# A change to a kernel

A Trainium2 kernel in raw Bass. Each change is traced through the code before it is run; then its result is given, and at the end why.

## The inputs

From the reference program:

~~~python
D_MODEL = 1024
BATCH = 1
SEQ = 256
DEPTH = 2
N_META = 16
A_HEADS = 8
A_HEAD_DIM = 64
KV_LATENT = 128
IDX_HEADS = 8
IDX_DIM = 64
TOPK_MAX = 256
Q_BLOCK = 128
R_HEADS = 4
R_QK_DIM = 64
R_V_DIM = 128
R_CHUNK = 128
ROPE_BASE = 10000.0
N_EXPERTS = 64
N_GROUPS = 8
TOP_GROUPS = 4
TOP_K = 8
D_EXPERT = 256
D_SHARED = 256
ROUTE_SCALE = 2.5
MOE_BLOCK = 128
DN_ALPHA = (2 * DEPTH) ** 0.25
DN_BETA = (8 * DEPTH) ** -0.25
EPS = 1e-6
IN_COLS = (A_HEADS * A_HEAD_DIM, KV_LATENT, IDX_HEADS * IDX_DIM, IDX_DIM, IDX_HEADS,
           R_HEADS * R_QK_DIM, R_HEADS * R_QK_DIM, R_HEADS * R_V_DIM, R_HEADS * R_V_DIM)
D_IN = sum(IN_COLS)
SPLIT_POINTS = tuple(int(v) for v in np.cumsum(IN_COLS)[:-1])
V_COL_START = SPLIT_POINTS[6]
V_COL_END = SPLIT_POINTS[7]
MIX_WIDTH = A_HEADS * A_HEAD_DIM + R_HEADS * R_V_DIM
kernel_name = "hymba_dsa_retnet_deepnorm_moe"
_drawn_inputs = setup_inputs
def setup_inputs(seed: int = 0) -> dict:
    key = jax.random.key(seed)
    ks = jax.random.split(key, 24)
    L = DEPTH
    def nrm(k, shape, scale):
        return jax.random.normal(k, shape, jnp.float32) * scale
    x = nrm(ks[0], (BATCH, SEQ, D_MODEL), 1.0)
    meta_tokens = nrm(ks[1], (N_META, D_MODEL), 1.0)
    w_in = nrm(ks[2], (L, D_MODEL, D_IN), D_MODEL ** -0.5)
    w_in = w_in.at[:, :, V_COL_START:V_COL_END].multiply(DN_BETA)
    w_uk = nrm(ks[3], (L, A_HEADS, A_HEAD_DIM, KV_LATENT), KV_LATENT ** -0.5)
    w_uv = nrm(ks[4], (L, A_HEADS, KV_LATENT, A_HEAD_DIM), KV_LATENT ** -0.5 * DN_BETA)
    kv_norm_w = 1.0 + nrm(ks[5], (L, KV_LATENT), 0.02)
    ret_norm_w = 1.0 + nrm(ks[6], (L, R_HEADS * R_V_DIM), 0.02)
    w_o = nrm(ks[7], (L, MIX_WIDTH, D_MODEL), MIX_WIDTH ** -0.5 * DN_BETA)
    ln1_g = 1.0 + nrm(ks[8], (L, D_MODEL), 0.02)
    ln1_b = nrm(ks[9], (L, D_MODEL), 0.02)
    w_router = nrm(ks[10], (L, D_MODEL, N_EXPERTS), D_MODEL ** -0.5)
    router_bias = nrm(ks[11], (L, N_EXPERTS), 0.01)
    w_gate = nrm(ks[12], (L, N_EXPERTS, D_MODEL, D_EXPERT), D_MODEL ** -0.5)
    w_up = nrm(ks[13], (L, N_EXPERTS, D_MODEL, D_EXPERT), D_MODEL ** -0.5)
    w_down = nrm(ks[14], (L, N_EXPERTS, D_EXPERT, D_MODEL), D_EXPERT ** -0.5 * DN_BETA)
    ws_gate = nrm(ks[15], (L, D_MODEL, D_SHARED), D_MODEL ** -0.5)
    ws_up = nrm(ks[16], (L, D_MODEL, D_SHARED), D_MODEL ** -0.5)
    ws_down = nrm(ks[17], (L, D_SHARED, D_MODEL), D_SHARED ** -0.5 * DN_BETA)
    ln2_g = 1.0 + nrm(ks[18], (L, D_MODEL), 0.02)
    ln2_b = nrm(ks[19], (L, D_MODEL), 0.02)
    return {"x": x, "meta_tokens": meta_tokens, "w_in": w_in, "w_uk": w_uk, "w_uv": w_uv,
            "kv_norm_w": kv_norm_w, "ret_norm_w": ret_norm_w, "w_o": w_o,
            "ln1_g": ln1_g, "ln1_b": ln1_b, "w_router": w_router, "router_bias": router_bias,
            "w_gate": w_gate, "w_up": w_up, "w_down": w_down,
            "ws_gate": ws_gate, "ws_up": ws_up, "ws_down": ws_down,
            "ln2_g": ln2_g, "ln2_b": ln2_b}
def setup_inputs(seed=0):
    import zlib
    import numpy as np
    out = dict(_drawn_inputs(seed))
    spreads = {}
    factors = {'kv_norm_w': 8.0, 'ret_norm_w': 3.068}
    for name, (base, spread) in spreads.items():
        noise = np.random.default_rng([zlib.crc32(name.encode()), seed]).standard_normal(out[name].shape)
        drawn = base * np.exp(spread * noise) if base else spread * noise
        out[name] = __import__('jax').numpy.asarray(drawn.astype(out[name].dtype))
    for name, factor in factors.items():
        out[name] = (out[name] * factor).astype(out[name].dtype)
    return out
~~~

## The kernel

This version passes the check below. Parts that the changes do not touch are left out, as marked.

~~~python
from contextlib import ExitStack
import numpy as np
import concourse.bass as bass
from concourse import mybir
F32 = mybir.dt.float32
I32 = mybir.dt.int32
ALU = mybir.AluOpType
ACT = mybir.ActivationFunctionType
AX = mybir.AxisListType.X
D = 1024
SEQ = 256
DEPTH = 2
META = 16
T = META + SEQ
# ... lines 15 to 17 left out
R_HEADS, R_QK, R_V = 4, 64, 128
E, GROUPS, TOP_GROUPS = 64, 8, 4
F = 256
EPS = 1e-6
ALPHA = (2 * DEPTH) ** 0.25
ROUTE_SCALE = 2.5
KC = D // 128
CHUNKS = [(0, 16), (16, 128), (144, 128)]
# ... lines 26 to 29 left out
PAIRS = E // 2
# ... lines 31 to 33 left out
XG = 4 * ROW
FAR = 4096.0
NEG = -1e30
TAKEN = -3e38
# ... lines 38 to 41 left out
QUERIES = [[0, 1, 2], [1, 2]]
FIRST = [0, META]
# ... lines 44 to 62 left out
FILL = [{2: ("qk2", 0, 4), 4: ("qk2", 4, 8), 6: ("qk0", 0, 8), 8: ("g1", 0, 4), 10: ("g1", 4, 8), 12: ("g2", 0, 4),
# ... lines 64 to 72 left out
NORMS = [(0, 0), (0, 1), (1, 0), (1, 1)]
NORM_ORDER = dict(TURN_ORDER)
NORM_ORDER[(1, 1)] = [1, 2]
NORM = dict(zip(NORMS, tally([NORM_ORDER[i] for i in NORMS])))
# ... lines 77 to 81 left out
OUT_BANKS = [(7,), (2, 3), (0, 1)]
SUM_BANKS = [(4,), (0, 1), (2, 3)]
EXTRA_SUMS = [EXTRA * len(row) for row in SUM_ORDER]
SCORED = [3, 5]
# ... lines 86 to 103 left out
def shape_constants():
# ... lines 105 to 109 left out
    for n, (t0, w) in enumerate(CHUNKS):
# ... lines 111 to 114 left out
    ahead = np.arange(T)[None, :] - p[:, None]
# ... lines 116 to 122 left out
    c["tri"] = np.tile((np.arange(8)[None, :] < np.arange(8)[:, None]).reshape(1, 64), (128, 1))
# ... lines 124 to 126 left out
def decoder_kernel(nc, a, out):
    ctx = ExitStack()
    with ctx:
        def sb(name, shape, dt=F32):
            return ctx.enter_context(nc.sbuf_tensor(name, shape, dt))
        def sem(name):
            return ctx.enter_context(nc.semaphore(name))
        def per_layer(name):
            return [sem(f"{name}_{l}") for l in range(DEPTH)]
        bank = [ctx.enter_context(nc.psum_tensor(f"bank{i}", [128, 512], F32)) for i in range(8)]
        ring = sb("ring", [128, 6, 4096])
        const = sb("const", [128, N_CONST])
        ROWS_AT, FEATURES_AT, REGION_AT, REGION = 0, 3 * D, 3 * D + KC * T, 15232
# ... lines 140 to 142 left out
        hT = arena[:, FEATURES_AT:REGION_AT].rearrange("p (k t) -> p k t", k=KC)
# ... lines 144 to 152 left out
        rbias = sb("rbias", [128, E])
# ... lines 154 to 170 left out
        best8 = sb("best8", [128, 8])
# ... lines 172 to 204 left out
        mo = carve([("xg", 2 * XG), ("xgT", 2 * 1024), ("slot7", 2048), ("selg", 2 * T), ("left", T),
                    ("gates", 192), ("logitT", T), ("score", 192),
                    ("biased", 192), ("best2", 192), ("grp", 24),
                    ("gt", 192), ("eq", 192), ("rank", 24), ("picked", 192), ("chosen", 192), ("tmp", 192),
                    ("gsum", 3), ("ginv", 3), ("cmax", 1), ("hid0", 256), ("quads", 256)])
# ... lines 210 to 228 left out
        gates = mo["gates"].rearrange("p (c e) -> p c e", c=3)
        rows3 = {n: mo[n].rearrange("p (c e) -> p c e", c=3)
                 for n in ("score", "biased", "best2", "grp", "rank", "picked", "chosen", "tmp")}
        cube = {n: mo[n].rearrange("p (c g e) -> p c g e", c=3, g=8) for n in ("best2", "gt", "eq", "biased")}
# ... lines 233 to 235 left out
        wsgu = region[:, 2 * XG:2 * XG + 4096].rearrange("p (k n) -> p k n", k=KC)
        rank_i = sb("rank_i", [128, 4 * PAIRS], I32)
# ... lines 238 to 256 left out
        small_moe = sem("small_moe")
# ... lines 258 to 316 left out
        h_ready_tok = sem("h_ready_tok")
# ... lines 318 to 325 left out
        router_copied = sem("router_copied")
        router_done = sem("router_done")
        score_ready = sem("score_ready")
# ... lines 329 to 334 stand in the diff
        quads_ready = per_layer("quads_ready")
        list_turned = per_layer("list_turned")
        ids_ready = per_layer("ids_ready")
        idf_ready = per_layer("idf_ready")
        count_ready = sem("count_ready")
        shared_done = sem("shared_done")
        shared_sig = sem("shared_sig")
# ... lines 342 to 380 left out
        def meta_quads(b, cols, rows=META):
# ... lines 382 to 384 left out
        def _(sp):
            def load_in(l, s, k0=0, k1=KC, arrived=None):
                src = w_in_v[l:l + 1, :, k0:k1, IN_COLS[s][0]:IN_COLS[s][1]].rearrange("l p k n -> (l p) k n")
                sp.dma_start(in_slot(s)[:, k0:k1, :], src).then_inc(arrived or w_in_in[s], 16)
# ... lines 389 to 406 left out
            def load_next_in(l, rounds, skipped=False):
                for s in range(6):
                    used, per = ((gates_used[l - 1], 1), (gu_done[l - 1], 1), (y_done[l - 1], 2))[s % 3]
                    sp.wait_ge(used, per * (rounds * PAIRS + PAIRS - 1 + s // 3))
# ... lines 411 to 430 left out
            for l in range(DEPTH):
# ... lines 432 to 446 left out
                sp.dma_start(wsgu[:, :, 0:F], wsg_v[l:l + 1].rearrange("l p (k n) -> (l p) k n", k=KC)).then_inc(ws_gate_up_in, 16)
                sp.dma_start(wsgu[:, :, F:2 * F], wsu_v[l:l + 1].rearrange("l p (k n) -> (l p) k n", k=KC)).then_inc(ws_gate_up_in, 16)
# ... lines 449 to 454 left out
                sp.wait_ge(h_ready_tok, NORM[(l, 0)][2])
                load_part(l, 2, 2, 0)
                sp.wait_ge(gates_ready, l + 1)
                for n in QUERIES[l]:
                    t0, w = CHUNKS[n]
# ... lines 460 to 466 stand in the diff
                sp.wait_ge(h_stored, (48, 80)[l])
                sp.wait_ge(gathered[0][l], 64)
                load_part(l, 2, 2, 2)
                hold_here(sp, count_ready, l + 1)
                most = sp.value_load(count_i[0:1, 0:1], min_val=0, max_val=T)
                def load_pairs(r):
                    with sp.Fori(1, PAIRS // 3) as i:
                        for group in range(3):
                            for part in range(3):
                                load_part(l, i * 3 + group, group, part, r * PAIRS + i * 3 + group - 2)
                    for p in range(PAIRS - 2, PAIRS):
                        for part in range(3):
                            load_part(l, p, p % 3, part, r * PAIRS + p - 2)
                load_pairs(0)
                with sp.If(most > CAP):
                    with sp.Fori(1, ROUNDS) as r:
                        for p in range(3):
                            for part in range(3):
                                load_part(l, p, p, part, r * PAIRS)
# ... lines 486 to 496 left out
        def _(pe):
            ident = k["ident"]
            mm = pe.matmul
            def turn_h(event, n):
# ... lines 501 to 504 left out
                else:
                    pe.wait_ge(xhat_act, NORM[event][n])
# ... lines 507 to 509 left out
                for half, b in enumerate(TURN_BANKS[event][n]):
                    per = KC if n == 0 else 4
                    for j in range(per):
                        last = pe.transpose(bank[b][:, j * w:(j + 1) * w], rows[:, half * 4 + j, :], ident[0:w, 0:w])
                    last.then_inc(hT_turned, 1)
            def features_ready(event, n):
                if n:
                    pe.wait_ge(hT_act, FEATURE_ACT[event][n])
                pe.wait_ge(hT_dve, FEATURE_DVE[event][n])
# ... lines 519 to 529 stand in the diff
                    for q, o in enumerate(meta_quads(SUM_BANKS[0][0], 256)):
                        last = mm(o, selg[:, u, 0:META], y_sb[:, u, q * 256:(q + 1) * 256], start=False, stop=stop,
                                  skip_group_check=True)
                else:
                    t0, w = CHUNKS[n]
                    last = mm(bank[SUM_BANKS[n][half]][0:w, :], selg[:, u, t0:t0 + w], y_sb[:, u, half * 512:(half + 1) * 512],
                              start=False, stop=stop, skip_group_check=True)
                return last
            def round_(l, r, shared_piece=None):
                def pair(p, u, group, turn, opens=False):
# ... lines 540 to 545 left out
                    for part in range(2):
                        if part == 1:
                            pe.wait_ge(slot_in[base + 1], arrived)
                        w = slot(base + part).rearrange("p e (k f) -> p e k f", k=KC)
                        for kk in range(KC):
                            for e in range(2):
                                last = mm(bank[5][64 * e:64 * e + 64, part * F:(part + 1) * F],
                                          xgT[:, u, kk, 64 * e:64 * e + 64], w[:, e, kk, :],
                                          start=(kk == 0), stop=(kk == KC - 1))
                        last.then_inc((gates_used[l], gu_done[l])[part], 1)
# ... lines 556 to 601 left out
            for l in range(DEPTH):
                before = "start" if l == 0 else (l - 1, 1)
                lo = FIRST[l]
# ... lines 605 to 700 left out
                def logits(m):
# ... lines 702 to 710 left out
                    mm(bank[2 + m % 2][:, 0:KEYS[n]], q, ckvT[:, 0:KEYS[n]], start=True, stop=True).then_inc(logits_done, 1)
# ... lines 712 to 720 left out
                def out_latent(at, group, members):
                    n, cols = jobs[members[0]][0], 128 * len(members)
# ... lines 723 to 740 left out
                for m in range(len(jobs) + 4):
# ... lines 742 to 750 left out
                    if m in FILL[l]:
                        name, k0, k1 = FILL[l][m]
# ... lines 753 to 843 left out
                pe.wait_ge(small_moe, l * 32 + 32)
                wr3 = wr[:, :].rearrange("p (k e) -> p k e", k=KC)
                def router(t0, t1):
                    for kk in range(KC):
                        last = mm(bank[4][0:E, t0:t1], wr3[:, kk, :], hT[:, kk, t0:t1], start=(kk == 0), stop=(kk == KC - 1))
                    last.then_inc(router_sums, 1)
                def turn_scores(ns, part):
                    pe.wait_ge(router_copied, l * 2 + part + 1)
                    for n in ns:
# ... lines 853 to 863 stand in the diff
                                          wsgu[:, kk, q * 128:(q + 1) * 128], start=(kk == 0), stop=(kk == KC - 1))
                    if k1 == KC:
                        last.then_inc(shared_done, 1)
                def turn_hidden(n):
# ... lines 868 to 870 left out
                    for j in range(2):
                        last = pe.transpose(b[:, c0 + j * w:c0 + (j + 1) * w], hidden[n][0:w, j * 128:(j + 1) * 128], ident[0:w, 0:w])
                    last.then_inc(hid_turned, 1)
                if l == 0:
                    features_ready((l, 0), 0)
# ... lines 876 to 902 stand in the diff
                    t0, w = CHUNKS[n]
                    if n == 0:
                        for q, o in enumerate(meta_quads(SUM_BANKS[0][0], 256)):
                            last = mm(o, k["alpha"][0:w, 0:w], h_tok[0:w, 0, q * 256:(q + 1) * 256], start=True, stop=False,
                                      skip_group_check=True)
                    else:
                        for half, b in enumerate(SUM_BANKS[n]):
                            last = mm(bank[b][:, :], k["alpha"], h_tok[:, n, half * 512:(half + 1) * 512], start=True, stop=False,
                                      skip_group_check=True)
                    return last
                def shared_down(n, pieces):
                    t0, w = CHUNKS[n]
                    pe.wait_ge(shared_ready, SHARED[l][n])
                    for at in pieces:
# ... lines 917 to 921 left out
                        for o, c0, cols in parts:
                            last = mm(o, hsT[:, j, t0:t0 + w], wsd[:, j, c0:c0 + cols], start=False, stop=False,
                                      skip_group_check=True)
                    return last
                pe.wait_ge(h_ready_tok, NORM[(l, 0)][2])
# ... lines 927 to 930 left out
                pe.wait_ge(score_ready, SCORED[l])
# ... lines 932 to 943 left out
                pe.wait_ge(shared_ready, SHARED[l][QUERIES[l][0] if l == 0 else 2])
# ... lines 945 to 960 left out
        def _(act):
            def copy(o, i, s):
                act.activation(o, i, ACT.Copy).then_inc(s, 1)
            def rows_to_features(event, n):
# ... lines 965 to 967 left out
                if event == "start":
                    copy(hT[:, 0:4, t0:t0 + w], b[:, 0:4 * w].rearrange("p (k t) -> p k t", k=4), hT_act)
                    return
                l, ph = event
                for kk in range(4):
                    last = act.activation(hT[:, kk, t0:t0 + w], b[:, kk * w:(kk + 1) * w], ACT.Identity,
                                          scale=ln_gT[:, ph, l, kk:kk + 1], bias=ln_bT[:, ph, l, kk:kk + 1])
                last.then_inc(hT_act, 1)
            def normalise(l, ph, n):
                act.wait_ge(ln_shift_ready, NORM[(l, ph)][n])
# ... lines 978 to 982 left out
                elif ph == 0:
                    last = act.activation(xhat[ph][0:w, 0, :], h_tok[0:w, 0, :], ACT.Identity, scale=scale, bias=bias)
                else:
# ... lines 986 to 992 stand in the diff
                    if ph == 1:
                        normalise(l, ph, n)
# ... lines 995 to 1000 stand in the diff
                if order[-1]:
                    rows_to_features((l, ph), order[-1])
            def round_(l, r):
                def two_pairs(i, first=False, final=False):
                    for u in range(2):
# ... lines 1006 to 1009 left out
                        act.activation(mo["sg"], bank[5][:, 0:F], ACT.Sigmoid).then_inc(sig_ready[l], 1)
# ... lines 1011 to 1017 left out
                with act.Fori(1, PAIRS // 2 - 1) as i:
                    two_pairs(i)
                two_pairs(PAIRS // 2 - 1, final=True)
            rows_to_features("start", 1)
            rows_to_features("start", 2)
            for l in range(DEPTH):
                lo = FIRST[l]
# ... lines 1025 to 1049 left out
                if l:
                    act.wait_ge(h_ready_tok, NORM[(l - 1, 1)][0])
# ... lines 1052 to 1113 left out
                def gate_sigmoid(n):
                    w, cols = (CHUNKS[n][1], 4 * R_V) if n else (128, R_V)
# ... lines 1116 to 1118 left out
                    act.activation(sg_tmp[0:w, 0:cols], gate[0:w, n, 0:cols], ACT.Sigmoid).then_inc(gate_sig, 1)
                act.wait_ge(index_added, l * 16 + 16)
                gate_sigmoid(RET_ORDER[l][0])
                for b in range(4):
                    act.wait_ge(out_a_done, l * 4 + b + 1)
                    copy(mixT[b][:, lo:T], bank[OUT_A_BANK[b]][:, 0:T - lo], out_a_ready)
# ... lines 1125 to 1131 left out
                def router_rows(t0, t1, part):
                    act.wait_ge(router_sums, l * 2 + part + 1)
                    copy(mo["logitT"][0:E, t0:t1], bank[4][0:E, t0:t1], router_copied)
                def scores(ns, part):
                    act.wait_ge(router_done, l * 2 + part + 1)
                    act.wait_ge(moe_clear, l + 1)
# ... lines 1138 to 1145 stand in the diff
                act.activation(mo["xg"], const[:, 0:2 * XG], ACT.Copy, scale=0.0).then_inc(rows_clear, 1)
                def shared_gate(n):
                    act.wait_ge(h_ready_tok, NORM[(l, 0)][1])
                    act.wait_ge(shared_done, SHARED[l][n])
                    w = CHUNKS[n][1]
                    if n:
                        act.activation(hidden[n], bank[7 - n][:, 0:F], ACT.Sigmoid).then_inc(shared_sig, 1)
# ... lines 1153 to 1176 left out
        def _(dve):
            steps = [0]
            def step(ins):
                steps[0] += 1
                ins.then_inc(dve_step, 1)
            def after_steps():
                dve.wait_ge(dve_step, steps[0])
# ... lines 1184 to 1206 left out
            def part_stats(l, ph, n, half):
                w = CHUNKS[n][1]
                dve.wait_ge(mix_done if ph == 0 else sums_done, (MIXED if ph == 0 else SUMMED)[l][(n, half)])
                if n == 0:
                    quads = meta_quads((OUT_BANKS if ph == 0 else SUM_BANKS)[0][0], 256)
# ... lines 1212 to 1229 left out
            def close_stats(l, ph, n):
# ... lines 1231 to 1235 left out
                dve.tensor_scalar(ln_var[0:w, n:n + 1], ln_mv[0:w, n, 1:2], EPS, None, ALU.add).then_inc(ln_var_ready, 1)
# ... lines 1237 to 1240 left out
            def shift(l, ph, n):
                w = CHUNKS[n][1]
                dve.wait_ge(ln_rstd_ready, NORM[(l, ph)][n])
# ... lines 1244 to 1249 left out
            def finish(l, ph, n):
                w = CHUNKS[n][1]
                dve.wait_ge(ln_par_in, (2 * l + ph + 1) * 32)
                dve.wait_ge(xhat_act, NORM[(l, ph)][n])
# ... lines 1254 to 1257 left out
                dve.tensor_tensor(h_tok[0:w, n, :], h_tok[0:w, n, :], ln_par[0:w, 1, :], ALU.add).then_inc(h_ready_tok, 1)
# ... lines 1259 to 1290 left out
            def last_norm(l):
                def centre(n):
                    dve.wait_ge(ln_par_in, (2 * l + 2) * 32)
                    for half, b in enumerate(SUM_BANKS[n]):
                        cols = slice(half * 512, (half + 1) * 512)
                        step(dve.scalar_tensor_tensor(xhat[1][:, n, cols], bank[b][:, :], ln_mv[:, n, 0:1], ln_par[:, 0, cols],
                                                      ALU.subtract, ALU.mult))
                def scale(n):
                    dve.wait_ge(ln_rstd_ready, NORM[(l, 1)][n])
                    after_steps()
                    dve.scalar_tensor_tensor(h_tok[:, n, :], xhat[1][:, n, :], ln_rstd[:, n:n + 1], ln_par[:, 1, :],
                                             ALU.mult, ALU.add).then_inc(out_ready, 1)
# ... lines 1303 to 1308 left out
            def make_lists(l, r, j0=0, j1=CAP // 8):
                left = mo["left"][0:64, FIRST[l]:T]
                for j in range(j0, j1):
                    eight = mo["list"][0:64, 8 * j:8 * j + 8]
                    dve.max(eight, left).then_inc(list_step[l], 1)
# ... lines 1314 to 1322 stand in the diff
                    dve.match_replace(left, eight, left, 0.0).then_inc(list_step[l], 1)
                    dve.wait_ge(list_step[l], 2 * j + 2)
            def repeat_lists(l, r):
                dve.wait_ge(list_step[l], r * (CAP // 4) + CAP // 4)
                dve.tensor_copy(mo["quads"][0:64, :].rearrange("p (h q s) -> p h q s", h=2, q=4),
# ... lines 1328 to 1336 stand in the diff
                def turned(q, u, arrived, first=False):
                    dve.wait_ge(gathered[u][l], r * 1024 + arrived * 64)
                    if not first:
                        dve.wait_ge(gu_done[l], r * 32 + q - 1)
# ... lines 1341 to 1344 left out
                def read_gate(q, u):
                    dve.scalar_tensor_tensor(mo["gpair"].rearrange("p (b e) -> p b e", b=4),
                                             xg[:, u, :, bass.ds(QUARTER + q * 2, 2)], 1.0,
                                             k["half"].rearrange("p (b e) -> p b e", b=4), ALU.mult, ALU.mult,
# ... lines 1349 to 1363 left out
                def two_pairs(i, first=False, final=False):
                    for u in range(2):
# ... lines 1366 to 1372 left out
                        dve.tensor_scalar(selg[:, u, lo:T], k["iota_t"][:, lo:T], mo["idf"][:, bass.ds(p, 1)],
                                          mo["gsel"][:, u:u + 1], ALU.is_equal, ALU.mult).then_inc(selg_ready[l], 1)
                        dve.wait_ge(sig_ready[l], r * 32 + p + 1)
                        dve.tensor_tensor(mo["ha"], mo["sg"], bank[5][:, 0:F], ALU.mult).then_inc(ha_ready[l], 1)
# ... lines 1377 to 1380 left out
                        dve.tensor_tensor(mo["h"], mo["ha"], bank[5][:, F:2 * F], ALU.mult).then_inc(h_ready[l], 1)
                        dve.wait_ge(ht_done[l], r * 32 + p + 1)
                        dve.tensor_copy(mo["h2"], bank[7][:, 0:F]).then_inc(ht_ready[l], 1)
# ... lines 1384 to 1392 left out
            for l in range(DEPTH):
                lo = FIRST[l]
# ... lines 1395 to 1399 left out
                dve.tensor_scalar(wi[:, 1:3, :], bank[6][:, 72:216].rearrange("p (c n) -> p c n", c=2)[:, :, 64:72],
                                  I_HEADS ** -0.5, None, ALU.mult).then_inc(wi_ready, 1)
                def proj(name):
                    dve.wait_ge(proj_done, PROJ[l][name])
                    dve.tensor_copy(qiT[:, int(name[-1]), lo:T], bank[PROJ_BANK[name]][:, 0:T - lo]).then_inc(proj_dve, 1)
                dve.wait_ge(ckv_ssq, l * 3 + 3)
                dve.tensor_scalar(ckv_var[:, :], ssq[:, :], 1.0 / LAT, EPS, ALU.mult, ALU.add).then_inc(ckv_var_ready, 1)
# ... lines 1407 to 1409 left out
                for n, (t0, w) in enumerate(CHUNKS):
                    dve.scalar_tensor_tensor(ckv[0:w, n, :], bank[7][0:w, n * 128:(n + 1) * 128], ckv_rstd[0:w, n:n + 1],
                                             kvn_w[0:w, :], ALU.mult, ALU.mult).then_inc(ckv_ready, 1)
# ... lines 1413 to 1415 left out
                def choose(n, first):
                    K = KEYS[n]
                    wk = work[:, 0:K]
                    for h in range(I_HEADS):
# ... lines 1420 to 1422 left out
                        dve.scalar_tensor_tensor(wk, rl[:, m % 2, 0:K], wi[:, n, h:h + 1], causal[n] if h == 0 else wk,
                                                 ALU.mult, ALU.add).then_inc(index_added, 1)
# ... lines 1425 to 1440 left out
                for m in range(len(jobs) + 4):
# ... lines 1442 to 1453 left out
                    if 1 <= m <= len(jobs):
                        dve.wait_ge(exp_done, jb + m)
                        dve.reciprocal(row_inv[:, m - 1:m], row_sum[:, m - 1:m]).then_inc(inv_ready, 1)
# ... lines 1457 to 1478 left out
                def ret_norm(n):
                    b = bank[RET_BANK[n]]
                    dve.wait_ge(ret_out, RET[l][n])
                    for c, rows, cols in ret_parts(n):
                        step(dve.bn_stats(ret_stats[rows, c, :], b[rows, cols]))
                    after_steps()
                    for c, rows, cols in ret_parts(n):
                        step(dve.bn_aggr(ret_mv[rows, c, :], ret_stats[rows, c, :]))
                    after_steps()
                    dve.tensor_scalar(ret_var[:, 4 * n:4 * n + 4], ret_mv[:, 4 * n:4 * n + 4, 1], EPS, None, ALU.add)\
                        .then_inc(ret_var_ready, 1)
                def ret_gate(n):
                    dve.wait_ge(ret_rstd_ready, RET[l][n])
                    for c, rows, cols in ret_parts(n):
                        step(dve.tensor_scalar(o_ret[rows, n, cols], bank[RET_BANK[n]][rows, cols],
                                               ret_mv[rows, c, 0:1], ret_rstd[rows, c:c + 1], ALU.subtract, ALU.mult))
                    dve.wait_ge(gate_ready, RET[l][n])
                    after_steps()
                    o, g_ = (o_ret[:, n, :], gate[:, n, :]) if n else (o_ret[:, 0, 0:R_V], gate[:, 0, 0:R_V])
                    dve.tensor_tensor(o, o, g_, ALU.mult).then_inc(ret_ready, 1)
# ... lines 1499 to 1502 left out
                    ret_norm(0)
                ret_gate(2)
                if l == 0:
# ... lines 1506 to 1561 stand in the diff
                    if n:
                        parts = [(hidden[n], bank[7 - n][:, 0:F], bank[7 - n][:, F:2 * F])]
                    else:
                        parts = [(hidden[0][0:w, q * 128:(q + 1) * 128], bank[7][32 * q:32 * q + w, 256:384],
                                  bank[7][32 * (q + 2):32 * (q + 2) + w, 256:384]) for q in range(2)]
                    for o, g, _ in parts:
                        step(dve.tensor_tensor(o, o, g, ALU.mult))
                    after_steps()
                    for o, _, u in parts:
                        last = dve.tensor_tensor(o, o, u, ALU.mult)
                    last.then_inc(hid_ready, 1)
                dve.wait_ge(chosen_turned, l + 1)
# ... lines 1574 to 1581 stand in the diff
                hold_here(dve, count_ready, l + 1)
                most = dve.value_load(count_i[0:1, 0:1], min_val=0, max_val=T)
                round_(l, 0, False, shared_hidden)
                with dve.If(most > CAP):
# ... lines 1586 to 1593 left out
        def _(pool):
            steps = [0]
            def step(ins):
                steps[0] += 1
                ins.then_inc(pool_step, 1)
            def after_steps():
                pool.wait_ge(pool_step, steps[0])
            step(pool.memset(half_pow[:, :], -0.5))
            after_steps()
# ... lines 1603 to 1607 left out
            def load_moe(l):
                pool.dma_start(wr, a["w_router"][l:l + 1].rearrange("l (p k) e -> (l p) (k e)", k=KC)).then_inc(small_moe, 16)
                pool.dma_start(rbias[:, :], a["router_bias"][l:l + 1, :].partition_broadcast(128)).then_inc(small_moe, 16)
# ... lines 1611 to 1613 left out
            def rstd(l, ph, n):
                w = CHUNKS[n][1]
                pool.wait_ge(ln_var_ready, NORM[(l, ph)][n])
                pool.tensor_tensor(ln_rstd[0:w, n:n + 1], ln_var[0:w, n:n + 1], half_pow[0:w, 0:1], ALU.pow)\
                    .then_inc(ln_rstd_ready, 1)
            def finish(l, n):
                rows = slice(0, CHUNKS[n][1])
                pool.wait_ge(ln_par_in, (2 * l + 1) * 32)
                pool.wait_ge(xhat_act, NORM[(l, 0)][n])
# ... lines 1623 to 1626 left out
                pool.tensor_tensor(h_tok[rows, n, :], h_tok[rows, n, :], ln_par[rows, 1, :], ALU.add).then_inc(h_ready_tok, 1)
# ... lines 1628 to 1649 left out
            pool.dma_start(retn_w0[:, :], a["ret_norm_w"][0:1, :].rearrange("l (h v) -> (l h) v", h=R_HEADS)
                           .unsqueeze(1).to_broadcast([R_HEADS, 32, R_V])).then_inc(retn_w0_in, 16)
            for l in range(DEPTH):
# ... lines 1653 to 1656 left out
                for j, n in enumerate((1, 2, 0)):
# ... lines 1658 to 1669 left out
                    pool.tensor_tensor(x[:, :, 1, :], xa[:, :, 1, :], xb[:, :, 1, :], ALU.add).then_inc(rot_ready, 1)
# ... lines 1671 to 1674 left out
                for n in RET_ORDER[l]:
                    w, cols, weight = (CHUNKS[n][1], 4 * R_V, retn_w) if n else (128, R_V, retn_w0)
                    pool.wait_ge(gate_sig, RET[l][n])
                    pool.tensor_tensor(gate[0:w, n, 0:cols], gate[0:w, n, 0:cols], sg_tmp[0:w, 0:cols], ALU.mult).then_inc(gate_mul, 1)
                    pool.wait_ge(gate_mul, RET[l][n])
                    pool.tensor_tensor(gate[0:w, n, 0:cols], gate[0:w, n, 0:cols], weight[0:w, :], ALU.mult).then_inc(gate_ready, 1)
# ... lines 1681 to 1684 left out
                pool.memset(mo["score"], 0.5).then_inc(moe_clear, 1)
# ... lines 1686 to 1689 left out
                for n in QUERIES[l]:
                    t0, w = CHUNKS[n]
                    pool.wait_ge(h_ready_tok, NORM[(l, 0)][n])
# ... lines 1693 to 1704 left out
                if l + 1 < DEPTH:
                    pool.wait_ge(gates_used[l], PAIRS - 2)
# ... lines 1707 to 1710 left out
                if l + 1 < DEPTH:
                    pool.wait_ge(h_ready_tok, NORM[(l, 1)][0])
# ... lines 1713 to 1732 left out
~~~

## The check

Each version is built for the chip and then run in the instruction-level simulator with its race detector on. The run must end, and the outputs must be finite and agree with the reference within bounds. A version can fail by a data race, a semaphore race, a deadlock, NaN or inf, wrong values, a read of memory that it has not written, or a refusal by the build. The simulator fills memory that was never written with NaN and refuses most reads of bytes that still belong to an earlier tile. The race detector takes semaphore waits and drains, with what follows from them, as order. Queue order serves between TensorE's matmuls and transposes, except in the row-tile case below; on another engine it does not order a compute instruction's write after an earlier compute instruction's read, whatever the distance. It also counts as data races, when nothing orders them, two engines on one PSUM bank and 32-partition quadrant, reads included; two matmuls from different row tiles of one tiling mode into one bank and quadrant; and two Pool instructions in which different Q7 cores both read or both write the same 16 partitions, the cores being counted from each operand's start partition. A wait on an engine's compute instruction covers its earlier compute instructions. Most reads of SBUF or PSUM bytes last written under another tensor's name are refused, padding included.

## Change 1, to the kernel above

~~~diff
--- before.py
+++ after.py
@@ -329,6 +329,7 @@
         chosen_ready = sem("chosen_ready")
         gates_ready = sem("gates_ready")
         chosen_turned = sem("chosen_turned")
+        chosen_counted = sem("chosen_counted")
         left_ready = sem("left_ready")
         sums_open = sem("sums_open")
         list_step = per_layer("list_step")
@@ -460,7 +461,7 @@
                     sp.dma_start(h_quads[t0:t0 + w, :, QUARTER:ROW], gates[0:w, n, :].unsqueeze(1).to_broadcast([w, 4, E]))\
                         .then_inc(gates_stored, 16)
                 sp.wait_ge(shared_done, SHARED[l][0 if l == 0 else 2])
-                sp.wait_ge(chosen_turned, l + 1)
+                sp.wait_ge(chosen_counted, l + 1)
                 sp.wait_ge(gates_stored, (48, 80)[l])
                 load_part(l, 2, 2, 1)
                 sp.wait_ge(sums_open, l + 1)
@@ -519,11 +520,12 @@
             def turn_lists(l, r):
                 hold_here(pe, quads_ready[l], r + 1)
                 own = ident[0:64, 0:64].rearrange("p (q e) -> p e q", e=2)
+                for b in range(4):
+                    last = mm(bank[7][:, PAIRS * b:PAIRS * (b + 1)], mo["quads"][0:64, 128 * (b % 2):128 * (b % 2) + 128],
+                              own[:, b // 2, :], start=True, stop=True)
+                last.then_inc(list_turned[l], 1)
                 for e in range(2):
-                    mm(bank[7][64 * e:64 * e + 64, 0:PAIRS], mo["list"][0:64, :], own[:, e, :], start=True, stop=True)
-                for b in range(4):
-                    last = mm(bank[7][:, PAIRS * (b + 1):PAIRS * (b + 2)], mo["quads"][0:64, 128 * (b % 2):128 * (b % 2) + 128],
-                              own[:, b // 2, :], start=True, stop=True)
+                    last = mm(bank[6][64 * e:64 * e + 64, 0:PAIRS], mo["list"][0:64, :], own[:, e, :], start=True, stop=True)
                 last.then_inc(list_turned[l], 1)
             def scatter(l, u, n, half, stop=False):
                 if n == 0:
@@ -853,11 +855,11 @@
                         t0, w = CHUNKS[n]
                         last = pe.transpose(bank[7][0:w, n * E:(n + 1) * E], mo["logitT"][0:E, t0:t0 + w], ident[0:E, 0:E])
                     last.then_inc(router_done, 1)
-                def shared(n, k0=0, k1=KC):
+                def shared(n, k0=0, k1=KC, cols=slice(0, 2 * F)):
                     t0, w = CHUNKS[n]
                     for kk in range(k0, k1):
                         if n:
-                            last = mm(bank[7 - n][0:w, :], hT[:, kk, t0:t0 + w], wsgu[:, kk, :], start=(kk == 0), stop=(kk == KC - 1))
+                            last = mm(bank[7 - n][0:w, cols], hT[:, kk, t0:t0 + w], wsgu[:, kk, cols], start=(kk == 0), stop=(kk == KC - 1))
                         else:
                             for q in range(4):
                                 last = mm(bank[7][32 * q:32 * q + META, 256:384], hT[:, kk, 0:META],
@@ -876,27 +878,31 @@
                 features_ready((l, 0), 1)
                 router(lo, 144)
                 pe.wait_ge(ws_gate_up_in, l * 32 + 32)
-                shared(1, 0, 2)
+                shared(1, 0, 1)
+                turn_scores(QUERIES[l][:-1], 0)
                 turn_h((l, 0), 2)
-                turn_scores(QUERIES[l][:-1], 0)
-                shared(1, 2, 4)
+                shared(1, 1, 2)
                 features_ready((l, 0), 2)
                 router(144, T)
-                shared(1, 4, 5)
+                shared(1, 2, 3, slice(0, F))
                 turn_scores([2], 1)
-                shared(1, 5, KC)
-                shared(2, 0, 5)
+                shared(1, 2, 3, slice(F, 2 * F))
+                shared(1, 3, KC)
+                shared(2, 0, 3)
                 pe.wait_ge(const_in, 16)
-                pe.wait_ge(chosen_ready, l + 1)
+                pe.wait_ge(chosen_ready, l * 2 + 2)
                 ch = rows3["chosen"]
                 for n in QUERIES[l]:
                     t0, w = CHUNKS[n]
-                    pe.transpose(bank[4][0:64, t0:t0 + w], ch[0:w, n, :], ident[0:w, 0:w])
+                    last = pe.transpose(bank[4][0:64, t0:t0 + w], ch[0:w, n, :], ident[0:w, 0:w])
+                last.then_inc(chosen_turned, 1)
+                shared(2, 3, 6)
+                pe.wait_ge(left_ready, l + 1)
                 for n in QUERIES[l]:
                     last = mm(bank[4][:, 448:512], k["ones"][0:CHUNKS[n][1], :], ch[0:CHUNKS[n][1], n, :],
                               start=(n == QUERIES[l][0]), stop=(n == 2))
-                last.then_inc(chosen_turned, 1)
-                shared(2, 5, KC)
+                last.then_inc(chosen_counted, 1)
+                shared(2, 6, KC)
                 if l == 0:
                     shared(0)
                 def open_sums(n):
@@ -986,7 +992,7 @@
                     for q, o in enumerate(meta_quads(SUM_BANKS[0][0], 256)):
                         last = act.activation(xhat[ph][0:w, 0, q * 256:(q + 1) * 256], o, ACT.Identity, scale=scale, bias=bias)
                 last.then_inc(xhat_act, 1)
-            def layer_norm(l, ph, between=None):
+            def layer_norm(l, ph, ahead=None, between=None):
                 act.wait_ge(ln_cols_in, 64)
                 order = NORM_ORDER[(l, ph)]
                 for j, n in enumerate(order):
@@ -995,6 +1001,8 @@
                     if j and order[j - 1]:
                         rows_to_features((l, ph), order[j - 1])
                     if ph == 0:
+                        if n == order[-1]:
+                            ahead()
                         normalise(l, ph, n)
                 if between:
                     between()
@@ -1138,8 +1146,7 @@
                     for n in ns:
                         w = CHUNKS[n][1]
                         act.activation(rows3["score"][0:w, n, :], bank[7][0:w, n * E:(n + 1) * E], ACT.Sigmoid).then_inc(score_ready, 1)
-                layer_norm(l, 0, lambda: router_rows(lo, 144, 0))
-                scores(QUERIES[l][:-1], 0)
+                layer_norm(l, 0, lambda: router_rows(lo, 144, 0), lambda: scores(QUERIES[l][:-1], 0))
                 router_rows(144, T, 1)
                 scores([2], 1)
                 act.wait_ge(const_in, 16)
@@ -1314,9 +1321,11 @@
                     hold_here(dve, list_step[l], r * (CAP // 4) + 2 * j + 1)
                     dve.match_replace(left, eight, left, 0.0).then_inc(list_step[l], 1)
                     hold_here(dve, list_step[l], r * (CAP // 4) + 2 * j + 2)
-            def first_lists(l):
+            def first_lists(l, between):
                 left = mo["left"][0:64, FIRST[l]:T]
                 for j in range(CAP // 8):
+                    if j == 1:
+                        between()
                     eight = mo["list"][0:64, 8 * j:8 * j + 8]
                     dve.max(eight, left).then_inc(list_step[l], 1)
                     dve.wait_ge(list_step[l], 2 * j + 1)
@@ -1328,9 +1337,10 @@
                                 mo["list"][0:64, :].rearrange("p (h s) -> p h s", h=2).unsqueeze(2).to_broadcast([64, 2, 4, 32]))\
                     .then_inc(quads_ready[l], 1)
             def read_lists(l, r):
-                dve.wait_ge(list_turned[l], r + 1)
-                dve.tensor_scalar(rank_i[:, :], bank[7][:, PAIRS:5 * PAIRS], -4.0, k["quarter"], ALU.mult, ALU.add).then_inc(ids_ready[l], 1)
-                dve.tensor_scalar(mo["idf"], bank[7][:, 0:PAIRS], -1.0, None, ALU.mult).then_inc(idf_ready[l], 1)
+                dve.wait_ge(list_turned[l], r * 2 + 1)
+                dve.tensor_scalar(rank_i[:, :], bank[7][:, 0:4 * PAIRS], -4.0, k["quarter"], ALU.mult, ALU.add).then_inc(ids_ready[l], 1)
+                dve.wait_ge(list_turned[l], r * 2 + 2)
+                dve.tensor_scalar(mo["idf"], bank[6][:, 0:PAIRS], -1.0, None, ALU.mult).then_inc(idf_ready[l], 1)
                 dve.wait_ge(idf_ready[l], r + 1)
             def round_(l, r, extra, shared_hidden=None):
                 lo = FIRST[l]
@@ -1506,56 +1516,64 @@
                     ret_gate(0)
                 mixer_norm(l)
                 s3 = rows3
+                def choose_experts(ns):
+                    nq, own_chunks = len(ns), slice(ns[0], ns[-1] + 1)
+                    part = {n: s3[n][:, own_chunks, :] for n in s3}
+                    cubes = {n: cube[n][:, own_chunks, :, :] for n in cube}
+                    step(dve.tensor_tensor(part["biased"], part["score"], rbias[:, :].unsqueeze(1).to_broadcast([128, nq, E]), ALU.add))
+                    after_steps()
+                    for n in ns:
+                        for gr in range(GROUPS):
+                            step(dve.max(cube["best2"][:, n, gr, :], cube["biased"][:, n, gr, :]))
+                    after_steps()
+                    step(dve.tensor_tensor(part["grp"], cubes["best2"][:, :, :, 0], cubes["best2"][:, :, :, 1], ALU.add))
+                    after_steps()
+                    other = part["grp"].unsqueeze(2).to_broadcast([128, nq, 8, 8])
+                    own = part["grp"].unsqueeze(3).to_broadcast([128, nq, 8, 8])
+                    step(dve.tensor_tensor(cubes["gt"], other, own, ALU.is_gt))
+                    step(dve.tensor_tensor(cubes["eq"], other, own, ALU.is_equal))
+                    after_steps()
+                    gt = mo["gt"].rearrange("p (c n) -> p c n", c=3)[:, own_chunks, :]
+                    eq = mo["eq"].rearrange("p (c n) -> p c n", c=3)[:, own_chunks, :]
+                    step(dve.tensor_tensor(eq, eq, k["tri"].unsqueeze(1).to_broadcast([128, nq, 64]), ALU.mult))
+                    after_steps()
+                    step(dve.tensor_tensor(gt, gt, eq, ALU.add))
+                    after_steps()
+                    step(dve.tensor_reduce(part["rank"], cubes["gt"], AX, ALU.add))
+                    after_steps()
+                    step(dve.tensor_scalar(part["rank"], part["rank"], TOP_GROUPS - 0.5, NEG, ALU.is_gt, ALU.mult))
+                    after_steps()
+                    step(dve.tensor_tensor(cubes["biased"], cubes["biased"], part["rank"].unsqueeze(3).to_broadcast([128, nq, 8, 8]),
+                                           ALU.add))
+                    after_steps()
+                    for n in ns:
+                        step(dve.max(best8[:, :], s3["biased"][:, n, :]))
+                        after_steps()
+                        step(dve.match_replace(s3["picked"][:, n, :], best8[:, :], s3["biased"][:, n, :], TAKEN))
+                        after_steps()
+                    dve.tensor_scalar(part["chosen"], part["picked"], -2e38, None, ALU.is_le).then_inc(chosen_ready, 1)
+                dve.wait_ge(small_moe, l * 32 + 32)
+                dve.wait_ge(h_ready_tok, NORM[(l, 0)][1])
+                dve.wait_ge(score_ready, SCORED[l] - 1)
+                choose_experts(QUERIES[l][:-1])
+                dve.wait_ge(h_ready_tok, NORM[(l, 0)][2])
+                dve.wait_ge(score_ready, SCORED[l])
+                choose_experts([2])
                 own_chunks = slice(QUERIES[l][0], 3)
                 nq = len(QUERIES[l])
                 part = {n: s3[n][:, own_chunks, :] for n in s3}
-                cubes = {n: cube[n][:, own_chunks, :, :] for n in cube}
-                dve.wait_ge(h_ready_tok, NORM[(l, 0)][2])
-                dve.wait_ge(score_ready, SCORED[l])
-                dve.wait_ge(small_moe, l * 32 + 32)
-                step(dve.tensor_tensor(part["biased"], part["score"], rbias[:, :].unsqueeze(1).to_broadcast([128, nq, E]), ALU.add))
-                after_steps()
-                for n in QUERIES[l]:
-                    for gr in range(GROUPS):
-                        step(dve.max(cube["best2"][:, n, gr, :], cube["biased"][:, n, gr, :]))
-                after_steps()
-                step(dve.tensor_tensor(part["grp"], cubes["best2"][:, :, :, 0], cubes["best2"][:, :, :, 1], ALU.add))
-                after_steps()
-                other = part["grp"].unsqueeze(2).to_broadcast([128, nq, 8, 8])
-                own = part["grp"].unsqueeze(3).to_broadcast([128, nq, 8, 8])
-                step(dve.tensor_tensor(cubes["gt"], other, own, ALU.is_gt))
-                step(dve.tensor_tensor(cubes["eq"], other, own, ALU.is_equal))
-                after_steps()
-                gt = mo["gt"].rearrange("p (c n) -> p c n", c=3)[:, own_chunks, :]
-                eq = mo["eq"].rearrange("p (c n) -> p c n", c=3)[:, own_chunks, :]
-                step(dve.tensor_tensor(eq, eq, k["tri"].unsqueeze(1).to_broadcast([128, nq, 64]), ALU.mult))
-                after_steps()
-                step(dve.tensor_tensor(gt, gt, eq, ALU.add))
-                after_steps()
-                step(dve.tensor_reduce(part["rank"], cubes["gt"], AX, ALU.add))
-                after_steps()
-                step(dve.tensor_scalar(part["rank"], part["rank"], TOP_GROUPS - 0.5, NEG, ALU.is_gt, ALU.mult))
-                after_steps()
-                step(dve.tensor_tensor(cubes["biased"], cubes["biased"], part["rank"].unsqueeze(3).to_broadcast([128, nq, 8, 8]),
-                                       ALU.add))
-                after_steps()
-                for n in QUERIES[l]:
-                    step(dve.max(best8[:, :], s3["biased"][:, n, :]))
-                    after_steps()
-                    step(dve.match_replace(s3["picked"][:, n, :], best8[:, :], s3["biased"][:, n, :], TAKEN))
-                    after_steps()
-                dve.tensor_scalar(part["chosen"], part["picked"], -2e38, None, ALU.is_le).then_inc(chosen_ready, 1)
-                dve.wait_ge(chosen_ready, l + 1)
+                gsum, ginv = mo["gsum"][:, own_chunks], mo["ginv"][:, own_chunks]
+                dve.wait_ge(chosen_ready, l * 2 + 2)
                 step(dve.tensor_tensor(part["tmp"], part["score"], part["chosen"], ALU.mult))
                 after_steps()
-                gsum, ginv = mo["gsum"][:, own_chunks], mo["ginv"][:, own_chunks]
                 step(dve.tensor_reduce(gsum, part["tmp"], AX, ALU.add))
-                after_steps()
-                step(dve.reciprocal(ginv, gsum))
-                after_steps()
-                dve.scalar_tensor_tensor(gates[:, own_chunks, :], part["tmp"], ROUTE_SCALE,
-                                         ginv.unsqueeze(2).to_broadcast([128, nq, E]), ALU.mult, ALU.mult)\
-                    .then_inc(gates_ready, 1)
+                def close_gates():
+                    after_steps()
+                    step(dve.reciprocal(ginv, gsum))
+                    after_steps()
+                    dve.scalar_tensor_tensor(gates[:, own_chunks, :], part["tmp"], ROUTE_SCALE,
+                                             ginv.unsqueeze(2).to_broadcast([128, nq, E]), ALU.mult, ALU.mult)\
+                        .then_inc(gates_ready, 1)
                 def shared_hidden(n):
                     dve.wait_ge(shared_sig, SHARED[l][n])
                     w = CHUNKS[n][1]
@@ -1574,8 +1592,9 @@
                 dve.scalar_tensor_tensor(mo["left"][0:64, lo:T], bank[4][0:64, lo:T], -1.0, k["iota_t"][0:64, lo:T],
                                          ALU.mult, ALU.mult).then_inc(left_ready, 1)
                 dve.wait_ge(left_ready, l + 1)
-                first_lists(l)
+                first_lists(l, close_gates)
                 repeat_lists(l, 0)
+                dve.wait_ge(chosen_counted, l + 1)
                 step(dve.tensor_reduce(mo["cmax"][0:1, :], bank[4][0:1, 448:512], AX, ALU.max))
                 after_steps()
                 dve.tensor_copy(count_i[0:1, :], mo["cmax"][0:1, :]).then_inc(count_ready, 1)
~~~

### Trace

1. The diff, hunk by hunk.
- New semaphore `chosen_counted`. SP waits for it instead of `chosen_turned`.
- `turn_lists`: the quads go first, to bank 7 columns 0:128, with one `list_turned`. The id lists then go to bank 6 columns 0:32, with a second.
- `shared` gains `cols`. PE order changes: `turn_scores` part 0 moves earlier, `shared(1)` is cut finer, transposes of `chosen` are signalled separately from the count into bank 4 columns 448:512.
- ACT `layer_norm` gains `ahead`; `router_rows` runs before the last `normalise`, `scores` after it.
- DVE: `first_lists` calls `between` at j = 1; `read_lists` waits on 2r+1 and 2r+2; expert choice runs twice per layer; `close_gates` is deferred; a wait on `chosen_counted` precedes `cmax`.

2. `chosen_counted`. It rises once per layer, after the ones matmul. SP and DVE wait for l+1. PE reaches it after `pe.wait_ge(left_ready, l + 1)`. DVE raises `left_ready` after `chosen_turned`, which now follows only the transposes. No cycle: transposes, `left`, count, `cmax`. The count writes bank 4 while DVE might read `bank[4][0:64, lo:T]`; the `left_ready` wait puts that read first. The start flag clears bits in bank 4, not the data.

3. Does the early `turn_scores` hang ACT? The call passes `router_rows` as `ahead` and `scores` as `between`. If the last chunk is 2, ACT does features of the preceding chunk, `router_rows(lo,144)`, `normalise(2)`, `scores`, then features of 2. PE does `router(lo,144)`, `shared(1,0,1)`, `turn_scores` (needs `router_copied` 2l+1, already raised), then `turn_h` of 2 (needs `normalise(2)`). ACT `scores` needs `router_done` 2l+1, raised before `turn_h`. No cycle on printed lines; DVE's `mixer_norm` body is left out.

4. Bank 7 between the two score parts: PE writes part 1 after `router_copied` 2l+2. That copy is issued on ACT after the part-0 sigmoids, and a wait covers earlier ones. Closed.

5. `shared(1)` slices: kk 0 with start over 512 columns; kk 1 whole; kk 2 as columns 0:256 then 256:512; kk 3 to 7 whole. Each kk is added once per column, and only kk 0 has start. `shared(2)` is 0:3, 3:6, 6:8. Complete.

6. `choose_experts`. `SCORED = [3, 5]`: part 0 waits for 2 and 4, which are the part-0 counts in layers 0 (two chunks) and 1 (3 + 1). Part 1 waits for 3 and 5. `chosen_ready` rises twice, so 2l+2 is right. `best8` is reused across the two calls, but each `match_replace` is a `step` with `after_steps`, and many waits precede the next `max`. Slices are per chunk. Rows beyond 16 in chunk 0 hold 0.5 from Pool's memset, which ACT orders by `moe_clear`.

7. `close_gates` at j = 1. `gsum` is a `step`; `after_steps` precedes the reciprocal and the final product. `gates_ready` rises once per layer. SP waits for it before storing; DVE needs nothing that SP issues behind that wait to get there. Closed.

8. `list_turned`: two per round, waits 1 and 2 for round 0, 3 and 4 for round 1. `rank_i` takes 4·32 = 128 columns from bank 7 at 0, matching the new writes; `idf` takes 32 columns from bank 6. Values agree. The two id matmuls write partitions 0:64 and 64:128, different column tiles with the same rows 0:64.

9. Who else holds bank 6 then? `shared(1)` writes `bank[7 - 1]`, that is bank 6: gate in columns 0:256, up in 256:512. Its readers are ACT, `act.activation(hidden[n], bank[7 - n][:, 0:F], ACT.Sigmoid)`, and DVE in `shared_hidden(1)`, which reads 0:256 and then 256:512. The new matmuls overwrite columns 0:32 of the gate. Are those readers finished first?

10. DVE's order is printed across this stretch: `first_lists`, `repeat_lists` (raises `quads_ready`), `cmax`, `count_ready`, `round_(l, 0, False, shared_hidden)`. So `shared_hidden(1)` can be called only inside `round_`, after `quads_ready` has risen. PE enters `turn_lists` on `hold_here(pe, quads_ready[l], r + 1)`. Nothing printed makes PE wait there for `hid_ready` or `shared_sig`.

11. Two orders inside `round_` are possible; its lines are left out. If `read_lists` comes first, which the gather's latency favours, `shared_hidden(1)` reads bank 6 after the id lists have replaced gate columns 0:32, and the shared expert's result is wrong. If `shared_hidden(1)` comes first, DVE reads bank 6 while PE may write it: the same bytes, same bank and quadrants, unordered. Only a PE wait on `hid_ready` ahead of `turn_lists` would close both.

12. ACT's sigmoid of bank 6 needs its own order before the PE write. DVE waits on `shared_sig` only inside `shared_hidden`, after `quads_ready`, so the DVE chain does not give it. In layer 0 the old writes to bank 7 beside `shared(0)` would need some PE wait on ACT, in left-out lines. In layer 1 there is no `shared(0)`, and the last earlier ACT readers of bank 7 are the score sigmoids, covered by `pe.wait_ge(score_ready, SCORED[l])`. That wait does not cover the later `shared_gate(1)` read of bank 6. The Trainium skill's PSUM page says two engines on one bank and quadrant at once collide, reads included.

13. Correction of scope: the old ids in bank 7 columns 0:32 met no live shared columns, since `shared(0)` sits at 256:384. The move to bank 6 therefore creates the hazard; it was not in the old code.

14. Weighing: semaphore counts, expert choice and score order hold. The serious place is bank 6 under `turn_lists`. The printed lines show no order between PE's write and the ACT and DVE reads of `shared(1)`; the remaining doubt is a left-out PE wait. The race detector would be expected to object before the outputs are compared; if ACT is covered in both layers, wrong values would follow instead.

Verdict before the run: it fails with a data race (chance of passing: 30 in 100).

### Result

The version failed with a data race.

~~~text
PsumBankConflict: PSUM bank conflict (core 0): PE WRITE(bank6) and the earlier Activation READ(bank6) both use PSUM bank 6, partitions 0-31, and nothing orders them: the earlier instruction is Activation instruction #404 and engine PE is only synchronized with Activation instructions through #402.
Prior Instruction I-6552 : ACT Activation wait:S[shared_done]>=4 out=[dt.float32@arena_set+11904:[[22528, 128], [1, 256]]] in=[dt.float32@bank6_set:[[512, 128], [1, 256]], 0, 1, 0] func=ActivationFunctionType.Sigmoid  update:S[shared_sig]++1
Current Instruction I-3904 :  PE Matmult out=[dt.float32@bank6_set:[[512, 64], [1, 32]]] in=[dt.float32@const_set:[[3161, 64], [2, 32]], dt.float32@arena_set+20328:[[22528, 64], [1, 64]]] start_tensor_calc=True stop_tensor_calc=True tile_size=(64, 64) tile_position=(0, 0) 
~~~

## Trying a fix

Step 12 found this: layer 0 raises `shared_done` three times, so 4 is layer 1's `shared(1)`. ACT #404 reads bank 6; PE is ordered through #402. Ids need a place clear of shared sums: bank 7, after `ids_ready`, so DVE's `rank_i` read cannot meet PE's write.

~~~diff
--- before.py
+++ after.py
@@ -525,6 +525,8 @@
                               own[:, b // 2, :], start=True, stop=True)
                 last.then_inc(list_turned[l], 1)
+                hold_here(pe, ids_ready[l], r + 1)
                 for e in range(2):
-                    last = mm(bank[6][64 * e:64 * e + 64, 0:PAIRS], mo["list"][0:64, :], own[:, e, :], start=True, stop=True)
+                    last = mm(bank[7][64 * e:64 * e + 64, 4 * PAIRS:5 * PAIRS], mo["list"][0:64, :], own[:, e, :],
+                              start=True, stop=True)
                 last.then_inc(list_turned[l], 1)
             def scatter(l, u, n, half, stop=False):
@@ -1341,5 +1343,5 @@
                 dve.tensor_scalar(rank_i[:, :], bank[7][:, 0:4 * PAIRS], -4.0, k["quarter"], ALU.mult, ALU.add).then_inc(ids_ready[l], 1)
                 dve.wait_ge(list_turned[l], r * 2 + 2)
-                dve.tensor_scalar(mo["idf"], bank[6][:, 0:PAIRS], -1.0, None, ALU.mult).then_inc(idf_ready[l], 1)
+                dve.tensor_scalar(mo["idf"], bank[7][:, 4 * PAIRS:5 * PAIRS], -1.0, None, ALU.mult).then_inc(idf_ready[l], 1)
                 dve.wait_ge(idf_ready[l], r + 1)
             def round_(l, r, extra, shared_hidden=None):
~~~

Bank 6 keeps the shared gate sums. Bank 7 columns 128:160 miss the quads and `shared(0)` at 256:384. `ids_ready` follows only the first `list_turned`, so the printed handshake has no cycle. The risk is a left-out DVE wait on later PE work ahead of `read_lists`, or a second fault in layer 1 that this one hid. A pass is likely. Chance of passing: 85 in 100.

The patched version passed the check.

The diff takes the list writes out of bank 6, and the pass shows that the `ids_ready` handshake ends in every round that the run reached; the patched version was not run on a chip. The patch cures the fault and keeps the quads first, but gives up the id matmuls' overlap with the `rank_i` read. "Clear of shared sums" holds by columns only: in layer 0 `shared(0)` sits in bank 7, and its order rests on left-out lines.

## Why change 1 failed

The rule, from the check and the message: two engines on one bank and 32-partition quadrant need an order, reads included, whichever columns they touch. Before the change the lists went only to bank 7. In layer 1 that bank holds no shared product, and its last printed ACT readers before the lists are the score sigmoids, covered by `pe.wait_ge(score_ready, SCORED[l])`.

A chip is exposed too: the Trainium skill's PSUM page reports that overlapping accesses collide with bad data, and the write can also destroy gate columns before DVE reads them.

The trace in hindsight. The forecast was right. Step 12 decided it: `score_ready` does not cover the later `shared_gate(1)` read in layer 1. Step 11's "Only a PE wait on `hid_ready`" is false: any PE wait that follows it in the chain would order the accesses too. In step 11's first order such a wait ahead of `turn_lists` would order nothing and would cause a deadlock, since DVE's `read_lists` waits for `list_turned` before `shared_hidden(1)` can raise `hid_ready`. Step 13 argues from "met no live shared columns"; disjoint columns give no safety, since the check counts bank and quadrant. What protects bank 7 in layer 1 is `score_ready`. Step 14's "wrong values would follow instead" omits step 11's other order, a DVE race. Steps 11 and 12 rested on left-out lines. The result settles the missing ACT order. The patched version has no `turn_lists` write to bank 6, so that DVE hazard is gone. In bank 7 the split needs its own order, which the PE wait on `ids_ready` gives.

To carry over. When a matmul output moves to another PSUM bank, list every other engine that reads or writes that bank in the same quadrants, per layer, and find the wait that orders each access against the new write; a read of the data that it overwrites must come before it. A wait on an earlier instruction of the reader does not cover a later one.
